# A change to a kernel

A Trainium2 kernel in raw Bass. Each change is traced through the code before it is run; then its result is given, and at the end why.

## The inputs

From the reference program:

~~~python
D_MODEL = 1024
BATCH = 1
SEQ = 512
DEPTH = 2
N_MIXERS = 2
N_POOL_LAYERS = (DEPTH + 1) // 2
N_ATTN_LAYERS = DEPTH // 2
POOL_WINDOWS = (2, 4, 8, 16)
N_POOL_GROUPS = len(POOL_WINDOWS)
POOL_GC = D_MODEL // N_POOL_GROUPS
HEAD_DIM = 64
N_HEADS = D_MODEL // HEAD_DIM
N_KV_HEADS = 4
N_GROUPS = N_HEADS // N_KV_HEADS
WINDOW = 128
BLOCK = 128
QKV_DIM = (N_HEADS + 2 * N_KV_HEADS) * HEAD_DIM
D_FF = 2816
CONV_W = 3
RMS_EPS = 1e-6
DEPTH_2 = 1
N_MIXERS_2 = 4
D_FF_2 = 4 * D_MODEL
CONV_KERNEL = 31
SHORT_CONV = 3
FOX_HEADS = 16
FOX_HEAD_DIM = D_MODEL // FOX_HEADS
Q_BLOCK = 128
GLA_HEADS = 4
GLA_DK = D_MODEL // 2
GLA_DV = D_MODEL
GLA_DK_HEAD = GLA_DK // GLA_HEADS
GLA_DV_HEAD = GLA_DV // GLA_HEADS
GLA_GATE_RANK = 16
GLA_TAU = 16.0
GLA_CHUNK = 64
_drawn_inputs = setup_inputs
def setup_inputs(seed=0):
    out = dict(first_inputs(seed))
    for name, value in second_inputs(seed + 1).items():
        if name != "x":
            out[name + "_2"] = value
    return out
def setup_inputs(seed=0):
    import zlib
    import numpy as np
    out = dict(_drawn_inputs(seed))
    spreads = {}
    factors = {'attn_b_qkv': 3.691,
     'attn_sinks': 3.156,
     'ffn_conv_b': 3.04,
     'a_b_in_2': 4.511,
     'a_ln_b_2': 5.132,
     'a_b_out_2': 3.093}
    for name, (base, spread) in spreads.items():
        noise = np.random.default_rng([zlib.crc32(name.encode()), seed]).standard_normal(out[name].shape)
        drawn = base * np.exp(spread * noise) if base else spread * noise
        out[name] = jnp.asarray(drawn.astype(out[name].dtype))
    for name, factor in factors.items():
        out[name] = (out[name] * factor).astype(out[name].dtype)
    return out
~~~

## The kernel

This version passes the check below. Parts that the changes do not touch are left out, as marked.

~~~python
from contextlib import ExitStack
import numpy as np
import concourse.bass as bass
from concourse import mybir
F32 = mybir.dt.float32
F32R = mybir.dt.float32r
ALU = mybir.AluOpType
ACT = mybir.ActivationFunctionType
AX_X = mybir.AxisListType.X
P = 128
D = 1024
T = 512
C = D // P
NBLK = T // P
EPS = 1e-6
WINDOWS = (2, 4, 8, 16)
PAD = max(WINDOWS)
HEADS, KV, HD = 16, 4, 64
REP = HEADS // KV
FF_PAIRS = 2816 // P
# ... lines 21 to 40 stand in the diff
WARM = 10
LN_FILL = (1, 6, 11)
LN_UNITS = 3
BAND_BANKS = (4, 5, 6, 7, 2, 3, 4, 5)
KT = 8
MASKED = -1.0e30
OVERLAY = 17584
MIX_STEPS = 16
VEC_PARTS = [("pool_b", C), ("pool_scale", C), ("g_mix0", C), ("g_mix1", C), ("g_ffn0", C), ("g_ffn1", C),
             ("g_final", C), ("g_mix2", C), ("g_mlp2", C), ("b_qkv", 12), ("b_in", 2 * C), ("conv_b", C),
             ("ln_g", C), ("ln_b", C), ("b_out", C), ("sinks", HEADS), ("glu", 2 * FF_PAIRS * 8),
             ("conv_w", C * TAPS)]
VEC = {}
# ... lines 54 to 58 left out
CST_DIST, CST_INV, CST_ID = 0, 2 * P, 2 * P + PAD
CST_COLS = CST_ID + P
# ... lines 61 to 63 left out
STEPS = [(pr, n, ih) for pr in range(2) for n in range(NBLK) for ih in range(2)]
# ... lines 65 to 76 left out
        self.unit, self.chain = unit, chain
        self.end_chain = chain + (2 * units if name == "pool" else units)
def plan(w):
    phases, unit, chain = {}, 0, 0
# ... lines 81 to 83 left out
        unit, chain = unit + units, ph.end_chain
    def add_mlp(kind, parts, per_part):
        order = [("up", 0)]
        for q in range(1, len(parts)):
            order += [("up", q), ("down", q - 1)]
        order.append(("down", len(parts) - 1))
        for what, q in order:
            if what == "up":
                add(f"{kind}_up{q}", w[f"{kind}_up{q}"], per_part * parts[q], C)
            else:
                add(f"{kind}_down{q}", w[f"{kind}_down{q}"], C, parts[q])
# ... lines 95 to 109 left out
def run(eng, step, n, peel_first=False, peel_last=False):
# ... lines 111 to 115 left out
    elif hi > lo:
# ... lines 117 to 120 left out
def build(nc, xT, vec_in, cst_in, w_in, out):
    ph, UNITS, CHAINS = plan(w_in)
    order = list(ph.values())
    with ExitStack() as ctx:
        def sb(name, shape, dt=F32, scope=ctx):
            return scope.enter_context(nc.sbuf_tensor(name, shape, dt))
# ... lines 127 to 132 left out
        with ExitStack() as own:
            ahi = sb("ahi", [P, 2, 8, T], F32R, own)
            alo = sb("alo", [P, 2, 8, T], F32R, own)
        with ExitStack() as own:
            zT = sb("zT", [P, 4, NBLK, 2 * P], F32, own)
            wg = sb("wg", [P, 4, 2, 2 * P], F32, own)
            near = sb("near", [P, 5, PAD + P + PAD], F32, own)
            mix = sb("mix", [P, 2, 4, P + PAD], F32, own)
            mixed = sb("mixed", [P, NBLK, 4, P + PAD], F32, own)
            zero = sb("zero", [P, T], F32R, own)
            pick = sb("pick", [P, NBLK, NBLK], F32, own)
            rms4 = sb("rms4", [P, NBLK], F32, own)
            rinv4 = sb("rinv4", [P, NBLK], F32, own)
        with ExitStack() as own:
            ohi = sb("ohi", [P, C, T], F32R, own)
        with ExitStack() as own:
            qkvT = sb("qkvT", [P, 12, T], F32, own)
            olo = sb("olo", [P, C, T], F32R, own)
            vt = sb("vt", [P, NBLK, 2, P], F32, own)
            prob = sb("prob", [P, 3, REP, 2 * P], F32, own)
            pT = sb("pT", [P, 2, 2, REP * P], F32, own)
            stat = sb("stat", [P, 6, NBLK * KV, REP], F32, own)
            pair_w = sb("pair_w", [P, SHIFTS, C * TAPS], F32, own)
            pair_id = sb("pair_id", [P, GROUP], F32, own)
        with ExitStack() as own:
            ylo = sb("ylo", [P, C, T], F32R, own)
            yhi = sb("yhi", [P, C, T], F32R, own)
        with ExitStack() as own:
            hv = sb("hv", [P, C, T], F32, own)
            hc = sb("hc", [P, HC, TAPS - 1 + T], F32, own)
            dg = sb("dg", [P, DIAGS, max(PE_TAPS) // SHIFTS, SHIFTS, GROUP], F32, own)
            tapped = sb("tapped", [P, PARTS, T], F32, own)
            shifted = sb("shifted", [P, 2, SHIFTS, max(PE_TAPS) - SHIFTS + T], F32, own)
        sb("overlay", [P, OVERLAY])
        res = sb("res", [P, C, T])
        raw = sb("raw", [P, SLOTS, KT * P])
        vec = sb("vec", [P, VEC_COLS])
        cst = sb("cst", [P, CST_COLS])
        ones = sb("ones", [P, P])
# ... lines 172 to 179 left out
        sq = sb("sq", [P, 2, T])
# ... lines 181 to 184 left out
        bank = [ctx.enter_context(nc.psum_tensor(f"bank{b}", [P, T], F32)) for b in range(8)]
        acc = bank[0:4]
        norm = bank[4:6]
# ... lines 188 to 201 left out
        xl_ready = sem("xl_ready")
# ... lines 203 to 247 left out
        pairs_loaded = sem("pairs_loaded")
        diag_ready = sem("diag_ready")
        conv_done = sem("conv_done")
# ... lines 251 to 257 left out
        stats_done = sem("stats_done")
# ... lines 259 to 289 left out
        def square_of(c):
            return sq[:, c] if c < 2 else tmp[:, c - 2] if c < 6 else gate[:, c - 6]
        on = slice(PAD, PAD + P + PAD)
# ... lines 293 to 300 left out
        pairs = acts = 0
        for name in ph:
            kind, _, part = name.rpartition("_up")
            if kind.startswith("ffn"):
                pair0[name], act0[name] = pairs, acts
                pairs, acts = pairs + FF_PARTS[int(part)], acts + FF_PARTS[int(part)]
            elif kind == "mlp":
                act0[name] = acts
                acts += MLP_PARTS[int(part)]
        def used(unit):
            return 2 * unit + 2 if isinstance(unit, int) and unit < 4 else unit + 5
        def is_added(unit):
            return isinstance(unit, int) and unit - ph["ain"].unit in ADDED
        def low_parts(unit):
            if isinstance(unit, int):
                return unit + 1 - sum(ph["ain"].unit + e <= unit for e in ADDED)
# ... lines 317 to 319 left out
        def wait_low(eng, unit, passed=0):
# ... lines 321 to 324 left out
        def passed(p):
            return len(ADDED) if p.unit > ph["aout"].unit else 0
# ... lines 327 to 330 left out
        def _(sp):
            def load(p, i, k):
                unit = p.unit + SLOTS * i + k
                if isinstance(unit, int) and unit < SLOTS:
                    free, at = None, unit - p.unit
                elif isinstance(i, int):
                    free, at = low_parts(unit - SLOTS), SLOTS * i + k
                else:
                    free, at = sp.snap(unit - SLOTS + 1 - passed(p)), sp.snap(SLOTS * i + k)
                if p.name == "ain":
                    at = at ^ 1
                src = p.weights[at] if isinstance(at, int) else \
                    p.weights[bass.ds(at, 1)].rearrange("o p n -> p (o n)")
                if is_added(unit - SLOTS):
                    sp.wait_ge(hi_done, unit - SLOTS + 1)
                elif free is not None:
                    sp.wait_ge(lo_done, free)
                sp.dma_start(raw[:, k, 0:p.tiles * P], src).then_inc(w_loaded[k], 16)
            def load_qkv(p, e):
                sp.wait_ge(lo_done, p.unit + e - SLOTS + 1)
                sp.dma_start(raw[:, e % SLOTS, :], p.weights[QKV_ORDER[e]]).then_inc(w_loaded[e % SLOTS], 16)
            def load_wo(p, e):
                kh, c = e // SLOTS, 2 * (e % SLOTS)
                sp.wait_ge(lo_done, p.unit + e - SLOTS + 1)
                sp.dma_start(raw[:, e % SLOTS, :].rearrange("p (c n) -> p c n", c=2),
                             p.weights[c:c + 2, :, 4 * kh * P:4 * (kh + 1) * P].rearrange("c p n -> p c n"))\
                    .then_inc(w_loaded[e % SLOTS], 16)
# ... lines 358 to 369 stand in the diff
                if c >= 2:
                    sp.wait_ge(conv_done, c - 1)
                for g in range(SHIFTS):
                    for s in range(SHIFTS):
                        sp.dma_start(shifted[s * GROUP:(s + 1) * GROUP, c % 2, g, 0:n],
                                     hc[g * GROUP:(g + 1) * GROUP, c % HC, s:s + n]).then_inc(hc_shifted[c % 2], 16)
            def load_conv_stage():
                ain, aout = ph["ain"], ph["aout"]
                shifts = {2 * c + KT - 2: c for c in range(C)}
                for n in range(ain.units + aout.units):
# ... lines 380 to 383 left out
            for p in order:
                if p.name == "ffn0_up0":
                    sp.wait_ge(x_in[3], 16)
                if p.name == "pool":
                    load(p, 0, 0)
                    sp.dma_start(res[:, 0:2, 2 * P:T], xT[:, 0:2, 2 * P:T]).then_inc(x_in[0], 16)
# ... lines 390 to 397 left out
                elif p.name == "ain":
                    load_conv_stage()
                elif p.name != "aout":
                    run(sp, lambda i: [load(p, i, k) for k in range(SLOTS)], p.units // SLOTS)
            last = ph["mlp_down3"]
            for c in range(C):
                sp.wait_ge(acc_free, last.chain + c + 1)
                sp.dma_start(out[:, c, :], res[:, c, :]).then_inc(stored, 16)
            sp.wait_ge(stored, 16 * C)
        @block.gpsimd
        def _(pool):
# ... lines 409 to 422 left out
            def add_squares(name):
                per = 2 if name == "ain" else 1
                for n in range(per * C):
                    which = n % 2 if name == "ain" else 0
                    x = (prod if name == "ain" and n // 2 % 2 else sq)[:, n % 2, :]
# ... lines 428 to 433 left out
            for s in range(len(STEPS)):
# ... lines 435 to 437 left out
                nc.gpsimd.tensor_tensor(a, a, stat[:, 5, s, :].rearrange("p (i o) -> p i o", o=1)
                                        .broadcast_to([P, REP, 2 * P - k0]), ALU.mult).then_inc(p_scaled, 1)
            for m in range(2 * C):
                at = slice(m // C * 2 * P, (m // C + 1) * 2 * P)
                pool.wait_ge(sq_ready, SQ["ffn1"] + m + 1)
                pool.wait_ge(ssum_ready, SS["ffn1"] + m + 1)
                nc.gpsimd.tensor_tensor(ssum[:, 0, at], ssum[:, 0, at], sq[:, m % 2, at], ALU.add)\
                    .then_inc(ssum_ready, 1)
            add_squares("ain")
            def add_low(e):
                weights = ph["ain"].weights[e ^ 1] if e < 2 * C else ph["aout"].weights[e - 2 * C]
                pool.wait_ge(low_negated, ADDED.index(e) + 1)
# ... lines 450 to 469 left out
        def _(pe):
# ... lines 471 to 474 left out
            def chain(p, i, k, hi, lo):
# ... lines 476 to 478 left out
                for t in range(p.tiles):
                    w = slice(t * P, (t + 1) * P)
                    mm = three(acc[k][:], whi[:, k, w], wlo[:, k, w], hi[:, t, :], lo[:, t, :],
                               t == 0, t == p.tiles - 1)
                mm.then_inc(chain_done, 1)
            def first_chains(name, norm_name, n=2):
# ... lines 485 to 487 left out
                for t in range(C):
# ... lines 489 to 494 left out
                    for k in range(n):
                        mm = three(acc[k][:], whi[:, k, w], wlo[:, k, w], xh[:, t, :], xl[:, t, :],
                                   t == 0, t == C - 1)
                        if t == C - 1:
                            mm.then_inc(chain_done, 1)
# ... lines 500 to 530 left out
            def project_pooled(g):
# ... lines 532 to 536 left out
                for h in range(2):
# ... lines 538 to 542 left out
                    for e in range(2):
                        b = 2 * h + e
                        for t in range(2):
                            mm = nc.tensor.matmul(acc[n % 4][:, e * 2 * P:(e + 1) * 2 * P],
                                                  res[:, 2 * g + t, b * P:(b + 1) * P], wg[:, g, t, :],
                                                  start=(t == 0), stop=(t == 1))
                    mm.then_inc(chain_done, 1)
            def token_sums():
                pe.wait_ge(all_summed, 1)
                for b in range(NBLK):
                    mm = nc.tensor.matmul(norm[0][:, 0:NBLK], square_of(4)[:, b * P:(b + 1) * P], pick[:, b, :],
                                          start=(b == 0), stop=(b == NBLK - 1))
                mm.then_inc(sqsum_done, 1)
            def window_mean(c):
# ... lines 557 to 565 left out
                for b in range(NBLK):
                    n = min(P + WINDOWS[g] - 1, T - b * P)
                    mm = nc.tensor.matmul(bank[BAND_BANKS[c]][:, b * P:b * P + n], zT[:, g, b, w], mixed[:, b, g, 0:n],
                                          start=False, stop=(b == NBLK - 1))
                mm.then_inc(mean_ready, 1)
# ... lines 571 to 586 left out
            def scores(s):
# ... lines 588 to 592 left out
                for i in range(2):
                    for half in range(2):
                        rows = slice(HD * half, HD * (half + 1))
                        mm = nc.tensor.matmul(acc[2 + half][:, i * 2 * P + k0:(i + 1) * 2 * P],
# ... lines 597 to 599 left out
                mm.then_inc(scores_done, 1)
            def transposes(s):
# ... lines 602 to 605 left out
                for b in range(keys(n) // P, 2):
                    for j in range(REP):
                        mm = nc.tensor.transpose(bank[4 + b][:, j * P:(j + 1) * P],
                                                 prob[:, s % 3, j, b * P:(b + 1) * P], ident)
                mm.then_inc(pT_done, 1)
            def values(s):
# ... lines 612 to 617 left out
                for half in range(2):
                    for b in range(b0, 2):
                        for i in range(2):
                            j = 2 * half + i
                            mm = nc.tensor.matmul(bank[6][HD * i:HD * (i + 1), half * P:(half + 1) * P],
                                                  vt[:, n - 1 + b, pr, HD * half:HD * (half + 1)],
                                                  pT[:, s % 2, b, j * P:(j + 1) * P], start=(b == b0), stop=(b == 1))
                mm.then_inc(pv_done, 1)
            def value_transposes(pr):
# ... lines 627 to 629 left out
                for n in range(NBLK):
                    mm = nc.tensor.transpose(bank[7][:, n * P:(n + 1) * P],
                                             qkvT[:, 10 + pr, n * P:(n + 1) * P], ident)
                mm.then_inc(vT_done, 1)
            def qkv_tile(x):
                u, t = FIRST_UNITS + x // C, x % C
                k, w = u % SLOTS, slice(t * P, (t + 1) * P)
# ... lines 637 to 639 left out
                mm = three(acc[u % 2][:], whi[:, k, w], wlo[:, k, w], xh[:, t, :], xl[:, t, :], t == 0, t == C - 1)
                if t == C - 1:
                    mm.then_inc(chain_done, 1)
            def wo_tile(x):
# ... lines 644 to 646 left out
                k, tok_ = unit % SLOTS, slice(th * 2 * P, (th + 1) * 2 * P)
                w = slice((4 * (c % 2) + t) * P, (4 * (c % 2) + t + 1) * P)
                last_pass = kh == 1 and th == 1
                at = acc[j % 2 + 2 * (last_pass and c % 4 >= 2)]
                if t == 0:
# ... lines 652 to 655 left out
                    elif last_pass and c in (2, 3):
# ... lines 657 to 659 left out
                mm = three(at[:, 0:2 * P], whi[:, k, w], wlo[:, k, w], ohi[:, 4 * kh + t, tok_],
                           olo[:, 4 * kh + t, tok_], t == 0, t == 3)
                if t == 3:
                    mm.then_inc(chain_done if wo_unit_end(j) else wo_done, 1)
# ... lines 664 to 671 left out
            last = len(STEPS) - 1
# ... lines 673 to 679 left out
            for s in range(last + 4):
                if s == 0:
                    dense(s)
                if 0 <= s - 2 <= last:
# ... lines 684 to 686 left out
                if s <= last:
# ... lines 688 to 697 left out
            def convolve(c):
                b = c % 2
                pe.wait_ge(hc_shifted[b], 16 * SHIFTS * SHIFTS * (c // 2 + 1))
                pe.wait_ge(diag_ready, c + 1)
                if c >= 2:
                    pe.wait_ge(hv_ready, c - 1)
                pairs = PE_TAPS[c] // SHIFTS
                for q in range(pairs):
                    for g in range(SHIFTS):
                        mm = nc.tensor.matmul(bank[6 + b][g * GROUP:(g + 1) * GROUP, :], dg[:, c % DIAGS, q, g, :],
                                              shifted[:, b, g, SHIFTS * q:SHIFTS * q + T],
                                              start=(q == 0), stop=(q == pairs - 1))
                mm.then_inc(conv_done, 1)
            def statistics(c):
                if c == 0:
# ... lines 713 to 722 stand in the diff
                for k in (2 * (c % 2), 2 * (c % 2) + 1) if c else ():
                    chain(p, c // 2, k, xh, xl)
                if c >= 1:
                    convolve(c - 1)
                if c >= 3:
                    statistics(c - 3)
            convolve(C - 1)
            for c in range(C - 3, C):
                statistics(c)
            def fill(n):
                for _ in range(n):
                    nc.tensor.matmul(acc[3][:, 0:P], ones[:], ones[:], start=True, stop=True)
            p = ph["aout"]
            pe.wait_ge(acc_free, p.chain)
# ... lines 737 to 744 stand in the diff
                pe.wait_ge(spread_ready, j + 1)
                for b in range(NBLK):
                    mm = nc.tensor.matmul(bank[6 + j][:, b * P:(b + 1) * P], ones[:], spread[:, b * P:(b + 1) * P],
                                          start=True, stop=True)
                mm.then_inc(spread_done, 1)
            fill(LN_FILL[2])
            for k in range(LN_UNITS):
                wait_low(pe, p.unit + k)
            for t in range(C):
                w = slice(t * P, (t + 1) * P)
# ... lines 755 to 759 left out
                for k in range(LN_UNITS):
                    mm = nc.tensor.matmul(acc[k][:], whi[:, k, w], ylo[:, t, :], start=False, stop=(t == C - 1))
                    if t == C - 1:
                        mm.then_inc(chain_done, 1)
# ... lines 764 to 767 left out
        def _(act):
            def split_hi(base, i, k, tiles=KT):
                if isinstance(i, int) and base + SLOTS * i + k >= UNITS:
                    return
                s, unit = k % SLOTS, base + SLOTS * i + k
                act.wait_ge(w_loaded[s], loads(base, i, k))
                if not (isinstance(unit, int) and unit < SLOTS):
                    act.wait_ge(chain_done, used(unit - SLOTS))
                nc.scalar.activation(whi[:, s, 0:tiles * P], raw[:, s, 0:tiles * P], ACT.Copy)\
                    .then_inc(hi_done, 1)
            def prepare(name, c, buf, reads_done):
# ... lines 779 to 786 left out
                nc.scalar.activation(row(xh, c), row(res, c), ACT.Copy, scale=gain).then_inc(xh_ready, 1)
                if name == "ain":
                    x = prod if buf else sq
                    nc.scalar.activation(x[:, 0, :], row(res, c), ACT.Square).then_inc(sq_ready, 1)
                    nc.scalar.activation(x[:, 1, :], row(res, c), ACT.Square, scale=v("g_final", c))\
                        .then_inc(sq_ready, 1)
                else:
                    nc.scalar.activation(sq[:, buf, :], row(res, c), ACT.Square).then_inc(sq_ready, 1)
            def root(name, which=0):
                act.wait_ge(norm_done, ND[name] + 1)
                nc.scalar.activation(rms[:], norm[which][:], ACT.Sqrt, scale=1.0 / D, bias=eps[:, 0:1])\
                    .then_inc(rms_ready, 1)
            def finish(name, norm_name, reads_done):
                p = ph[name]
                def step(i):
                    for k in range(SLOTS):
                        if not (name == "aout" and isinstance(i, int) and i == 0 and k == 0):
                            split_hi(p.unit, i, k + AHEAD)
# ... lines 805 to 807 left out
            def plain(name, peel_last=False):
                p = ph[name]
                run(act, lambda i: [split_hi(p.unit, i, k + AHEAD) for k in range(SLOTS)], p.units // SLOTS,
                    peel_last=peel_last)
            def ffn_up(name, layer, buf, first, buffer_free):
                p = ph[name]
                pair_base, act_base, q0 = pair0[name], act0[name], pair0[name] % FF_PAIRS
                def step(i):
                    for b in range(2):
                        pair = pair_base + 2 * i + b
                        for j in range(2):
                            k = 2 * b + j
                            split_hi(p.unit, i, k + AHEAD)
# ... lines 821 to 825 left out
                            nc.scalar.activation(tmp[:, k, :], u[:, k, 2:2 + T], ACT.Identity,
                                                 scale=col(vec, par + 2), bias=col(vec, par + 3))\
# ... lines 828 to 864 left out
            act.dma_start(vec[:, 0:head], vec_in[:, 0:head]).then_inc(head_loaded, 16)
            act.dma_start(res[:, 0:2, 0:2 * P], xT[:, 0:2, 0:2 * P]).then_inc(x_half, 16)
            for q in range(4):
                if q:
                    act.dma_start(res[:, 2 * q:2 * q + 2, :], xT[:, 2 * q:2 * q + 2, :]).then_inc(x_in[q], 16)
                if q == 1:
                    act.dma_start(cst[:], cst_in).then_inc(cst_loaded, 16)
            act.dma_start(vec[:, head:], vec_in[:, head:]).then_inc(vec_loaded, 16)
# ... lines 873 to 882 left out
            def weigh_pooled(g):
                act.wait_ge(w_loaded[g], 16)
                nc.scalar.activation(wg[:, g, 0, :].rearrange("p (o n) -> p o n", o=2),
                                     raw[:, g, 0:4 * P].rearrange("p (o t n) -> p o t n", o=2, t=2)[:, :, 0, :],
                                     ACT.Copy, scale=v("g_mix0", 2 * g)).then_inc(hi_done, 1)
# ... lines 888 to 891 left out
            def evict_pooled(n):
# ... lines 893 to 895 left out
                nc.scalar.activation(zT[:, g, 2 * h:2 * h + 2, :], acc[n % 4][:].rearrange("p (b d) -> p b d", b=2),
                                     ACT.Copy).then_inc(acc_free, 1)
# ... lines 898 to 925 left out
            for c in range(C):
# ... lines 927 to 930 left out
                if c == 4:
                    split_hi(0, 0, 6)
# ... lines 933 to 935 left out
            def qkv_out(u):
                m = QKV_ORDER[u]
                act.wait_ge(acc_free, p.chain + u + 1)
                if m < C:
                    act.wait_ge(q_scales, 2)
                    nc.scalar.activation(row(qkvT, m), tmp[:, u % SLOTS, :], ACT.Identity, bias=qb[:, m:m + 1],
                                         scale=qs[:, m:m + 1]).then_inc(qkv_ready, 1)
# ... lines 943 to 945 left out
            def copy_v(pr):
                act.wait_ge(vT_done, pr + 1)
                nc.scalar.activation(vt[:, :, pr, :], bank[7][:].rearrange("p (n d) -> p n d", n=NBLK),
                                     ACT.Copy).then_inc(v_ready, 1)
# ... lines 950 to 957 left out
            def copy_pT(s):
# ... lines 959 to 962 left out
                for b in range(b0, 2):
                    last = nc.scalar.activation(pT[:, s % 2, b, :], bank[4 + b][:], ACT.Copy)
                last.then_inc(pT_ready, 1)
            def out_hi(s):
                act.wait_ge(pv_done, s + 1)
                nc.scalar.activation(o_at(ohi, s), bank[6][:, 0:2 * P].rearrange("p (j q) -> p j q", j=2), ACT.Copy)\
                    .then_inc(o_hi, 1)
            def prepare_half(m):
                th, c = divmod(m, C)
                at = slice(th * 2 * P, (th + 1) * 2 * P)
# ... lines 973 to 975 left out
                nc.scalar.activation(xh[:, c, at], res[:, c, at], ACT.Copy, scale=v("g_ffn1", c)).then_inc(xh_ready, 1)
                nc.scalar.activation(sq[:, m % 2, at], res[:, c, at], ACT.Square).then_inc(sq_ready, 1)
            last = len(STEPS) - 1
            act.wait_ge(vec_loaded, 16)
            act.wait_ge(cst_loaded, 16)
            for m in range(FIRST_UNITS):
                split_hi(p.unit, 0, m + AHEAD)
# ... lines 983 to 987 left out
            for s in range(last + 4):
                if s in QKV_OUT_SLOT:
                    qkv_out(QKV_OUT_SLOT[s])
                if 0 <= s - 2 <= last:
# ... lines 992 to 996 left out
                for m in SPLIT_SLOT.get(s, ()):
                    split_hi(p.unit, 0, m)
                if s <= last:
                    exps(s)
                if s >= HALF_SLOT:
                    prepare_half(2 * (s - HALF_SLOT))
                    prepare_half(2 * (s - HALF_SLOT) + 1)
            for m in range(2 * (last + 4 - HALF_SLOT), 2 * C):
                if m in (C + 1, C + 3, C + 5):
                    split_hi(wo.unit, 0, C + (m - C) // 2)
# ... lines 1007 to 1025 stand in the diff
                    if n >= PARTS:
                        m = n - PARTS
                        cm = next(j for j in range(C) if m < sum(POOL_TAPS[:j + 1]))
                        act.wait_ge(tapped_steps, sum(POOL_TAPS[:cm]) - cm + max(m - sum(POOL_TAPS[:cm]), 1))
                    tap = PE_TAPS[c] + k
                    nc.scalar.activation(tapped[:, n % PARTS, :], hc[:, c % HC, tap:tap + T], ACT.Identity,
                                         scale=v("conv_w", c * TAPS + tap),
                                         bias=v("conv_b", c) if k == 0 else 0.0).then_inc(tapped_ready, 1)
            nc.scalar.activation(eps[:, 3:4], eps[:, 0:1], ACT.Sqrt)
            def negate_high(e):
                act.wait_ge(hi_done, p.unit + e + 1)
                nc.scalar.activation(wlo[:, e % SLOTS, :], whi[:, e % SLOTS, :].bitcast(F32), ACT.Copy, scale=-1.0)\
                    .then_inc(low_negated, 1)
            def square(c):
                act.wait_ge(hv_ready, c + 1)
                if c >= 2:
                    act.wait_ge(stats_done, c - 1)
                nc.scalar.activation(sq[:, c % 2, :], hv[:, c, :], ACT.Square).then_inc(hv_squared, 1)
            def sigmoid(c):
                act.wait_ge(acc_free, p.chain + 2 * c + 1)
                nc.scalar.activation(gate[:, c % 2, :], tmp[:, 2 * (c % 2), :], ACT.Sigmoid,
                                     bias=v("b_in", C + c)).then_inc(sig_ready, 1)
            split_hi(p.unit, 0, AHEAD)
            act.wait_ge(rinv_ready, 6)
            nc.scalar.activation(rms[:], rinv[:], ACT.Sqrt, scale=1.0 / D, bias=eps[:, 1:2])\
# ... lines 1051 to 1057 stand in the diff
                act.wait_ge(hc_ready, c + 2)
# ... lines 1059 to 1088 stand in the diff
                        negate_high(2 * c + e + AHEAD)
            nc.scalar.activation(eps[:, 4:5], eps[:, 0:1], ACT.Sqrt)
            square(C - 2)
            square(C - 1)
            act.wait_ge(stats_done, C)
            nc.scalar.activation(token_sums_of, norm[0][:], ACT.Copy).then_inc(sums_out, 1)
            act.wait_ge(moments, 4)
            nc.scalar.activation(rms[:, 4 * NBLK:5 * NBLK], rms[:, 3 * NBLK:4 * NBLK], ACT.Sqrt).then_inc(rms_ready, 1)
            nc.scalar.activation(eps[:, 4:5], eps[:, 0:1], ACT.Silu)
            for c in range(C):
                act.wait_ge(ln_scaled, c + 1)
                nc.scalar.activation(hv[:, c, :], hv[:, c, :], ACT.Silu, scale=v("ln_g", c), bias=v("ln_b", c))\
                    .then_inc(ln_silu, 1)
                act.wait_ge(ln_silu, c + 1)
                nc.scalar.activation(yhi[:, c, :], hv[:, c, :], ACT.Copy).then_inc(ln_hi, 1)
# ... lines 1104 to 1106 left out
        def _(dve):
# ... lines 1108 to 1115 left out
            def prepare(name, c):
                gain = col(gfm, c) if name == "ain" else v(GAIN[name], c)
                dve.wait_ge(xh_ready, X[name] + c + 1)
                V.scalar_tensor_tensor(row(xl, c), row(res, c), gain, row(xh, c).bitcast(F32),
                                       op0=ALU.mult, op1=ALU.subtract).then_inc(xl_ready, 1)
# ... lines 1121 to 1130 left out
            def finish(name, norm_name, out_bias=None):
                p = ph[name]
                def step(i):
                    for k in range(SLOTS):
                        c = SLOTS * i + k
                        if out_bias:
                            V.scalar_tensor_tensor(row(res, c), row(res, c), v("g_final", c), r1[:],
                                                   op0=ALU.mult, op1=ALU.mult).then_inc(x2_ready, 1)
# ... lines 1139 to 1144 left out
                        if not (name == "aout" and isinstance(i, int) and i == 0 and k == 0):
                            split_lo(p.unit, i, k + AHEAD)
                        prepare(norm_name, c)
                run(dve, step, C // SLOTS, peel_first=(name == "aout"))
            def plain_down(name, peel_last=False):
                p = ph[name]
                def step(i):
                    for k in range(SLOTS):
                        split_lo(p.unit, i, k + AHEAD)
                        add_residual(p, i, k)
                run(dve, step, C // SLOTS, peel_last=peel_last)
            def ffn_up(name, layer, buf, first, rinv_count):
                p = ph[name]
                pair_base, act_base, q0 = pair0[name], act0[name], pair0[name] % FF_PAIRS
                def step(i):
                    for b in range(2):
                        pair = pair_base + 2 * i + b
                        par = VEC["glu"] + ((layer * FF_PAIRS + q0) * 2 + 2 * b) * 4 + 16 * i
                        split_lo(p.unit, i, 2 * b + AHEAD)
                        if first and isinstance(i, int) and i == 0 and b == 0:
                            invert(first, rinv_count)
                        for j in range(2):
                            k = 2 * b + j
                            dve.wait_ge(chain_done, p.chain + SLOTS * i + k + 1)
                            V.tensor_tensor(u[:, k, 2:2 + T], acc[k][:], rinv[:], ALU.mult).then_inc(acc_free, 1)
                        for shift, done, before in ((1, tap1_done, tap2_done), (0, tap0_done, tap1_done)):
                            for j in range(2):
                                k = 2 * b + j
                                dve.wait_ge(before, 2 * pair + j + 1)
                                V.scalar_tensor_tensor(tmp[:, k, :], u[:, k, shift:shift + T],
                                                       col(vec, par + 4 * j + shift), tmp[:, k, :],
                                                       op0=ALU.mult, op1=ALU.add).then_inc(done, 1)
# ... lines 1177 to 1185 left out
            def mlp_up(name, buf, first, rinv_count):
                p, act_base = ph[name], act0[name]
                def step(i):
                    for k in range(SLOTS):
# ... lines 1190 to 1194 left out
                        V.tensor_tensor(u[:, k, 2:2 + T], acc[k][:], rinv[:], ALU.mult).then_inc(acc_free, 1)
                        dve.wait_ge(acc_free, p.chain + SLOTS * i + k + 1)
                        V.scalar_tensor_tensor(tmp[:, k, :], u[:, k, 2:2 + T], 0.0, u[:, k, 2:2 + T],
                                               op0=ALU.max, op1=ALU.mult).then_inc(prod_ready, 1)
# ... lines 1199 to 1237 left out
            V.tensor_tensor(gfm[:], vec[:, VEC["g_final"]:VEC["g_final"] + C],
                            vec[:, VEC["g_mix2"]:VEC["g_mix2"] + C], ALU.mult).then_inc(setup, 1)
            def weigh_pooled(g):
                dve.wait_ge(hi_done, g + 1)
                V.tensor_scalar(wg[:, g, 1, :].rearrange("p (o n) -> p o n", o=2),
                                raw[:, g, 0:4 * P].rearrange("p (o t n) -> p o t n", o=2, t=2)[:, :, 1, :],
                                v("g_mix0", 2 * g + 1), None, ALU.mult).then_inc(lo_done, 1)
# ... lines 1245 to 1253 left out
            def window_weights():
                dve.wait_ge(near_steps, 6)
                for g, win in enumerate(WINDOWS):
                    V.scalar_tensor_tensor(mix[:, 0, g, :], near[:, g + 1, on], 1.0 / win, near[:, 0, on],
                                           op0=ALU.mult, op1=ALU.subtract).then_inc(mix_steps, 1)
                for g, win in enumerate(WINDOWS):
                    e = win - 1
                    V.tensor_tensor(mix[:, 1, g, 0:e], near[:, g + 1, PAD:PAD + e], cst[:, CST_INV:CST_INV + e],
                                    ALU.mult).then_inc(mix_steps, 1)
# ... lines 1263 to 1268 left out
            def weigh_mixed(b):
                V.tensor_scalar(mixed[:, b], mix[:, 0], rinv4[:, b:b + 1], None, ALU.mult).then_inc(mixed_dve, 1)
            def add_pooled(c):
                dve.wait_ge(mean_ready, c + 1)
                dve.wait_ge(res_biased, c + 1)
                V.scalar_tensor_tensor(res[:, c, :], bank[BAND_BANKS[c]][:], v("pool_scale", c), res[:, c, :],
                                       op0=ALU.mult, op1=ALU.add).then_inc(pooled, 1)
# ... lines 1276 to 1308 left out
            def qkv_evict(u):
# ... lines 1310 to 1312 left out
                V.tensor_tensor(tmp[:, u % SLOTS, :], acc[u % SLOTS if u < FIRST_UNITS else u % 2][:], rinv[:],
                                ALU.mult).then_inc(acc_free, 1)
            def front(s):
# ... lines 1316 to 1329 left out
                at = VEC["sinks"] + 8 * pr
                sinks = vec[:, at:at + 8].rearrange("p (h i) -> p h i", h=2)[:, :, 2 * ih:2 * ih + 2]
                V.tensor_scalar(stat[:, 1, s, :], stat[:, 0, s, :], -1.0, None, ALU.mult).then_inc(max_steps, 1)
# ... lines 1333 to 1343 left out
            def prepare_half(m):
                th, c = divmod(m, C)
                at = slice(th * 2 * P, (th + 1) * 2 * P)
                dve.wait_ge(xh_ready, X["ffn1"] + m + 1)
                V.scalar_tensor_tensor(xl[:, c, at], res[:, c, at], v("g_ffn1", c), xh[:, c, at].bitcast(F32),
                                       op0=ALU.mult, op1=ALU.subtract).then_inc(xl_ready, 1)
            def wo_add(j):
# ... lines 1351 to 1355 left out
                at = acc[j % 2 + 2 * (kh == 1 and th == 1 and c % 4 >= 2)]
                half = res[:, c, th * 2 * P:(th + 1) * 2 * P]
                V.tensor_tensor(half, at[:, 0:2 * P], half, ALU.add)\
                    .then_inc(acc_free if wo_unit_end(j) else wo_free, 1)
            last = len(STEPS) - 1
# ... lines 1361 to 1363 left out
            V.tensor_tensor(qb[:], vec[:, VEC["b_qkv"]:VEC["b_qkv"] + C], qs[:], ALU.mult)\
                .then_inc(q_scales, 1)
            for m in range(FIRST_UNITS):
                split_lo(p.unit, 0, m + AHEAD)
# ... lines 1368 to 1370 left out
            for s in range(last + 4):
# ... lines 1372 to 1375 left out
                if 0 <= s - 1 <= last:
                    denominators(s - 1)
                if s <= last:
# ... lines 1379 to 1390 left out
            wo_add(2 * (last + 3 - WO_SLOT) + 1)
            for m in range(2 * (last + 4 - HALF_SLOT), 2 * C):
# ... lines 1393 to 1399 left out
            V.memset(hc[:, :, 0:TAPS - 1], 0.0).then_inc(hc_ready, 1)
            def own_taps(c):
                return range(PE_TAPS[c] + POOL_TAPS[c], TAPS - LATE_TAPS[c])
            def late_taps(c):
                return range(TAPS - LATE_TAPS[c], TAPS)
            def own_tap(c, n, k):
                x, w = hc[:, c % HC, k:k + T], v("conv_w", c * TAPS + k)
                if n == 0:
                    V.tensor_scalar(taps[:], x, w, None, ALU.mult).then_inc(tap_steps, 1)
                    return
                dve.wait_ge(tap_steps, sum(len(own_taps(j)) for j in range(c)) + n)
                V.scalar_tensor_tensor(hv[:, c, :] if n == len(own_taps(c)) - 1 else taps[:], x, w, taps[:],
                                       op0=ALU.mult, op1=ALU.add).then_inc(tap_steps, 1)
            def late_tap(c, n, k):
                x, w, at = hc[:, c % HC, k:k + T], v("conv_w", c * TAPS + k), bank[6 + c % 2][:]
                if n == 0:
                    dve.wait_ge(conv_done, c + 1)
# ... lines 1417 to 1422 stand in the diff
                if own_taps(c):
                    dve.wait_ge(tap_steps, sum(len(own_taps(j)) for j in range(c + 1)))
                    V.tensor_tensor(hv[:, c, :], part, hv[:, c, :], ALU.add).then_inc(own_added, 1)
                    part = hv[:, c, :]
                    dve.wait_ge(own_added, sum(1 for j in range(c + 1) if own_taps(j)))
                dve.wait_ge(late_steps, sum(LATE_TAPS[:c + 1]))
                dve.wait_ge(conv_done, c + 1)
                V.tensor_tensor(hv[:, c, :], bank[6 + c % 2][:], part, ALU.add).then_inc(hv_ready, 1)
            def evict(c, j):
# ... lines 1432 to 1435 left out
                V.tensor_tensor(taps[:] if j else tmp[:, k, :], acc[k][:], rinv[:], ALU.mult).then_inc(acc_free, 1)
            def gated(c):
# ... lines 1438 to 1440 left out
                if c >= HC:
                    dve.wait_ge(tapped_ready, sum(POOL_TAPS[:c - HC + 1]))
                    dve.wait_ge(conv_done, c - HC + 1)
                V.scalar_tensor_tensor(hc[:, c % HC, TAPS - 1:TAPS - 1 + T], taps[:], v("b_in", c),
                                       gate[:, c % 2, :], op0=ALU.add, op1=ALU.mult).then_inc(hc_ready, 1)
                dve.wait_ge(hc_ready, c + 2)
            for c in range(C):
                if c == 0:
                    split_lo(p.unit, 0, AHEAD)
                    dve.wait_ge(norm_done, ND["ain"] + 2)
                    V.tensor_scalar(rinv[:], norm[0][:], EPS, None, ALU.mult).then_inc(rinv_ready, 1)
                    dve.wait_ge(rinv_ready, 5)
                    V.tensor_tensor(rinv[:], norm[1][:], rinv[:], ALU.add).then_inc(rinv_ready, 1)
                    V.memset(ssum[:], 0.0).then_inc(ssum_ready, 1)
                    dve.wait_ge(rms_ready, RR["ain"] + 1)
                    V.reciprocal(rinv[:], rms[:]).then_inc(rinv_ready, 1)
                    dve.wait_ge(rinv_ready, 7)
# ... lines 1458 to 1463 stand in the diff
                split_at = [next(n for n in range(rounds) if issued[n] >= m) for m in (1, 5)]
                gate_at = next((n for n in range(rounds) if issued[n] >= GATE_AT), rounds - 1)
                gated_at = next((n for n in range(rounds) if issued[n] >= LAST_GATED), rounds - 1)
                for n in range(rounds):
                    for j in range(2):
                        if n == split_at[j] and c < C - 1 and (c or j) and 2 * c + j + AHEAD not in ADDED:
                            split_lo(p.unit, 0, 2 * c + j + AHEAD)
                    if n == gate_at and c < C - 1:
                        evict(c + 1, 0)
                    if n == gated_at and c == C - 2:
                        gated(C - 1)
                    if n < len(own):
                        own_tap(c, n, own[n])
                    if 0 <= n - LATE_START[c] < len(late):
                        late_tap(c - 1, n - LATE_START[c], late[n - LATE_START[c]])
# ... lines 1479 to 1483 left out
            def low(c):
                dve.wait_ge(ln_hi, c + 1)
                V.tensor_tensor(ylo[:, c, :], hv[:, c, :], yhi[:, c, :].bitcast(F32), ALU.subtract)\
                    .then_inc(ln_lo, 1)
            def spread_out(at, e):
                V.tensor_tensor(at.rearrange("p (b q) -> p b q", b=NBLK),
                                ident.rearrange("p (o q) -> p o q", o=1).broadcast_to([P, NBLK, P]),
                                rinv[:, e:e + NBLK].rearrange("p (b o) -> p b o", o=1).broadcast_to([P, NBLK, P]),
                                ALU.mult).then_inc(spread_ready, 1)
            sums = norm[1][:, 0:2 * NBLK].rearrange("p (b s) -> p s b", s=2)
            mean, mean_sq, var, safe, std = (rms[:, e * NBLK:(e + 1) * NBLK] for e in range(5))
            dve.wait_ge(sqsum_done, 2)
            V.tensor_scalar(mean, sums[:, 0, :], 1.0 / D, None, ALU.mult).then_inc(moments, 1)
            dve.wait_ge(moments, 1)
            V.tensor_tensor(mean_sq, mean, mean, ALU.mult).then_inc(moments, 1)
            dve.wait_ge(moments, 2)
            V.scalar_tensor_tensor(var, sums[:, 1, :], 1.0 / D, mean_sq, op0=ALU.mult, op1=ALU.subtract)\
# ... lines 1501 to 1507 left out
            V.scalar_tensor_tensor(rinv[:, NBLK:2 * NBLK], mean, -1.0, rinv[:, 0:NBLK],
                                   op0=ALU.mult, op1=ALU.mult).then_inc(moments, 1)
            dve.wait_ge(moments, 5)
            spread_out(offsets_on_diagonal, NBLK)
            for c in range(C):
                dve.wait_ge(spread_done, 1)
                V.tensor_tensor(hv[:, c, :], bank[6][:], hv[:, c, :], ALU.mult).then_inc(ln_mult, 1)
                dve.wait_ge(spread_done, 2)
                dve.wait_ge(ln_mult, c + 1)
                V.tensor_tensor(hv[:, c, :], bank[7][:], hv[:, c, :], ALU.add).then_inc(ln_scaled, 1)
# ... lines 1518 to 1527 left out
def kernel(**inputs):
# ... lines 1529 to 1534 left out
    for layer in range(2):
        wi = a["ffn_w_in"][layer].reshape(D, 2, FF_PAIRS, P).transpose(0, 2, 1, 3).reshape(D, -1)
        at = 0
        for q, n in enumerate(FF_PARTS):
            w[f"ffn{layer}_up{q}"] = _units(wi[:, 2 * at * P:2 * (at + n) * P])
            w[f"ffn{layer}_down{q}"] = _units(a["ffn_w_out"][layer][at * P:(at + n) * P])
# ... lines 1541 to 1551 left out
    at = 0
# ... lines 1553 to 1558 left out
    parts = {
# ... lines 1560 to 1572 left out
    cst = np.ascontiguousarray(np.concatenate([near, inv, np.eye(P, dtype=np.float32)], axis=1))
# ... lines 1574 to 1582 left out
~~~

## The check

Each version is built for the chip and then run in the instruction-level simulator with its race detector on. The run must end, and the outputs must be finite and agree with the reference within bounds. A version can fail by a data race, a semaphore race, a deadlock, NaN or inf, wrong values, a read of memory that it has not written, or a refusal by the build. The simulator fills memory that was never written with NaN and refuses most reads of bytes that still belong to an earlier tile. The race detector takes semaphore waits and drains, with what follows from them, as order. Queue order serves between TensorE's matmuls and transposes, except in the row-tile case below; on another engine it does not order a compute instruction's write after an earlier compute instruction's read, whatever the distance. It also counts as data races, when nothing orders them, two engines on one PSUM bank and 32-partition quadrant, reads included; two matmuls from different row tiles of one tiling mode into one bank and quadrant; and two Pool instructions in which different Q7 cores both read or both write the same 16 partitions, the cores being counted from each operand's start partition. A wait on an engine's compute instruction covers its earlier compute instructions. Most reads of SBUF or PSUM bytes last written under another tensor's name are refused, padding included.

## Change 1, to the kernel above

~~~diff
--- before.py
+++ after.py
@@ -21,20 +21,20 @@
 FF_PARTS = (8, 8, 6)
 MLP_PARTS = (8, 8, 8, 8)
 TAPS = 31
-PE_TAPS = (8, 6, 6, 4, 6, 6, 14, 18)
-SHIFTS = 2
+PE_TAPS = (8, 8, 8, 8, 8, 12, 24, 16)
+SHIFTS = 4
 GROUP = P // SHIFTS
 GATE_AT = 8
 DIAGS = 3
-POOL_TAPS = (11, 10, 9, 9, 9, 9, 8, 7)
-LATE_TAPS = (0, 6, 8, 11, 11, 12, 4, 0)
-LATE_START = (2, 2, 2, 0, 0, 0, 0, 4)
+POOL_TAPS = (10, 9, 9, 8, 8, 8, 7, 7)
+LATE_TAPS = (2, 4, 6, 9, 11, 9, 0, 0)
+LATE_START = (2, 2, 2, 0, 0, 0, 0, 0)
 PARTS = 9
-LAST_DIAGS = 5
+GATE_PRODUCTS = 6
 HC = 3
-LAST_GATED = 14
-LOW_AT = {6: (0, 8), 7: (0, 10), 8: (1, 5), 9: (1, 7), 10: (2, 5), 11: (2, 7), 12: (3, 6), 13: (3, 8), 14: (4, 6),
-          15: (4, 8), 16: (5, 7), 17: (7, 3), 18: (7, 6), 19: (7, 6)}
+LAST_GATED = 9
+LOW_AT = {6: (0, 7), 7: (0, 9), 8: (1, 5), 9: (1, 7), 10: (2, 5), 11: (2, 7), 12: (3, 5), 13: (3, 7), 14: (4, 5),
+          15: (4, 7), 16: (5, 6), 17: (7, 3), 18: (7, 6), 19: (7, 6)}
 ADDED = tuple(LOW_AT)
 SLOTS = 4
 AHEAD = 3
@@ -358,12 +358,11 @@
             def load_pairs():
                 w, i = VEC["conv_w"], CST_ID
                 for s in range(SHIFTS):
-                    rows = slice(s * GROUP, (s + 1) * GROUP)
+                    rows, n = slice(s * GROUP, (s + 1) * GROUP), C * TAPS - s
                     sp.dma_start(pair_id[rows, :], cst_in[0:GROUP, i:i + GROUP]).then_inc(pairs_loaded, 16)
-                    for g in range(SHIFTS):
-                        n = C * TAPS - s
-                        sp.dma_start(pair_w[rows, g, 0:n], vec_in[g * GROUP:(g + 1) * GROUP, w + s:w + s + n])\
-                            .then_inc(pairs_loaded, 16)
+                    sp.dma_start(pair_w[rows, :, 0:n],
+                                 vec_in[:, w + s:w + s + n].rearrange("(g p) n -> p g n", g=SHIFTS))\
+                        .then_inc(pairs_loaded, 16)
             def shift_hc(c):
                 n = PE_TAPS[c] - SHIFTS + T
                 sp.wait_ge(hc_ready, c + 2)
@@ -713,10 +712,12 @@
                     pe.wait_ge(rms_ready, RR["ain"] + 2)
                 pe.wait_ge(hv_ready, c + 1)
                 pe.wait_ge(hv_squared, c + 1)
-                nc.tensor.matmul(norm[0][0:GROUP, :], ones[:, 0:GROUP], hv[:, c, :],
-                                 start=(c == 0), stop=(c == C - 1))
-                nc.tensor.matmul(norm[0][GROUP:P, :], ones[:, 0:GROUP], sq[:, c % 2, :],
-                                 start=(c == 0), stop=(c == C - 1)).then_inc(stats_done, 1)
+                for j, x in enumerate((hv[:, c, :], sq[:, c % 2, :])):
+                    for h in range(2):
+                        rows, at = slice((2 * j + h) * GROUP, (2 * j + h + 1) * GROUP), slice(h * T // 2, (h + 1) * T // 2)
+                        mm = nc.tensor.matmul(norm[0][rows, at], ones[:, 0:GROUP], x[:, at],
+                                              start=(c == 0), stop=(c == C - 1))
+                mm.then_inc(stats_done, 1)
             for c in range(C):
                 if c == 0:
                     first_chains("ain", "ain")
@@ -737,8 +738,9 @@
             fill(LN_FILL[0])
             pe.wait_ge(sums_out, 1)
             for b in range(NBLK):
+                i = CST_ID + GROUP * (b // 2)
                 mm = nc.tensor.matmul(norm[1][:, 2 * b:2 * b + 2], token_sums_of[:, b * P:(b + 1) * P],
-                                      cst[:, CST_ID:CST_ID + P:GROUP], start=True, stop=True)
+                                      cst[:, i:CST_ID + P:2 * GROUP], start=True, stop=True)
             mm.then_inc(sqsum_done, 1)
             fill(LN_FILL[1])
             for j, spread in enumerate((scales_on_diagonal, offsets_on_diagonal)):
@@ -1007,19 +1009,6 @@
                 prepare_half(m)
             feed_forward("ffn1", FF_PARTS, 1, "ain")
             p = ph["ain"]
-            def diagonals(c, part=0, parts=1):
-                if c >= DIAGS and part == 0:
-                    act.wait_ge(conv_done, c - DIAGS + 1)
-                if c == 0:
-                    act.wait_ge(pairs_loaded, 16 * SHIFTS * (SHIFTS + 1))
-                pairs = PE_TAPS[c] // SHIFTS
-                for q in range(part * pairs // parts, (part + 1) * pairs // parts):
-                    e = c * TAPS + SHIFTS * q
-                    for g in range(SHIFTS):
-                        last = nc.scalar.activation(dg[:, c % DIAGS, q, g, :], pair_id[:], ACT.Copy,
-                                                    scale=pair_w[:, g, e:e + 1])
-                if part == parts - 1:
-                    last.then_inc(diag_ready, 1)
             def products(c, ks):
                 for k in ks:
                     n = sum(POOL_TAPS[:c]) + k
@@ -1051,7 +1040,6 @@
                 .then_inc(rms_ready, 1)
             nc.scalar.activation(r1[:], norm[0][:], ACT.Sqrt, scale=1.0 / D, bias=eps[:, 0:1])\
                 .then_inc(rms_ready, 1)
-            diagonals(0)
             sigmoid(0)
             split_hi(p.unit, 0, AHEAD + 1)
             for c in range(C):
@@ -1059,30 +1047,22 @@
                 products(c, range(2))
                 if 2 <= c < C - 1:
                     square(c - 2)
-                products(c, range(2, LAST_DIAGS))
                 if c + 1 == C - 1:
-                    diagonals(c + 1, 0, 2)
-                    products(c, range(LAST_DIAGS, LAST_DIAGS + 1))
+                    products(c, range(2, GATE_PRODUCTS))
                     sigmoid(c + 1)
-                    products(c, range(LAST_DIAGS + 1, POOL_TAPS[c]))
+                    products(c, range(GATE_PRODUCTS, POOL_TAPS[c]))
                 else:
-                    products(c, range(LAST_DIAGS, POOL_TAPS[c]))
-                if c < C - 1:
-                    if c < C - 2:
-                        e = 2 * (c + AHEAD) - (c == 0)
+                    products(c, range(2, POOL_TAPS[c]))
+                if c < C - 2:
+                    e = 2 * (c + AHEAD) - (c == 0)
+                    split_hi(p.unit, 0, e)
+                    sigmoid(c + 1)
+                    if e in ADDED:
+                        negate_high(e)
+                    for e in range(2 * (c + AHEAD) + (c > 0), min(2 * (c + AHEAD) + 2, 2 * C + 1)):
                         split_hi(p.unit, 0, e)
-                        sigmoid(c + 1)
-                        if e in ADDED:
-                            negate_high(e)
-                    if c + 1 == C - 1:
-                        diagonals(c + 1, 1, 2)
-                    else:
-                        diagonals(c + 1)
-                    if c < C - 2:
-                        for e in range(2 * (c + AHEAD) + (c > 0), min(2 * (c + AHEAD) + 2, 2 * C + 1)):
-                            split_hi(p.unit, 0, e)
-                            negate_high(e)
-                else:
+                        negate_high(e)
+                elif c == C - 1:
                     square(c - 2)
                     for e in range(3):
                         split_hi(p.unit, 0, 2 * c + e + AHEAD)
@@ -1417,6 +1397,16 @@
                 else:
                     dve.wait_ge(late_steps, sum(LATE_TAPS[:c]) + n)
                 V.scalar_tensor_tensor(at, x, w, at, op0=ALU.mult, op1=ALU.add).then_inc(late_steps, 1)
+            def diagonals(c):
+                if c >= DIAGS:
+                    dve.wait_ge(conv_done, c - DIAGS + 1)
+                if c == 0:
+                    dve.wait_ge(pairs_loaded, 16 * 2 * SHIFTS)
+                n, e = PE_TAPS[c] // SHIFTS, c * TAPS
+                V.tensor_tensor(dg[:, c % DIAGS, 0:n], pair_id[:].rearrange("p (q g n) -> p q g n", q=1, g=1)
+                                .broadcast_to([P, n, SHIFTS, GROUP]),
+                                pair_w[:, :, e:e + PE_TAPS[c]:SHIFTS].rearrange("p g (q n) -> p q g n", n=1)
+                                .broadcast_to([P, n, SHIFTS, GROUP]), ALU.mult).then_inc(diag_ready, 1)
             def collect(c):
                 part = prod[:, c % 2, :]
                 dve.wait_ge(tapped_steps, sum(POOL_TAPS[:c + 1]) - c - 1)
@@ -1458,6 +1448,10 @@
                     evict(0, 0)
                 if c < C - 1:
                     gated(c)
+                if c == 0:
+                    diagonals(0)
+                if c < C - 1:
+                    diagonals(c + 1)
                 own, late = own_taps(c), late_taps(c - 1) if c else []
                 rounds = max(len(own), LATE_START[c] + len(late))
                 issued = [min(n, len(own)) + min(max(n - LATE_START[c], 0), len(late)) for n in range(rounds)]
~~~

### Trace

**Step 1. The hunks, in order.**
- Constants: SHIFTS 2→4, so GROUP 64→32. PE_TAPS, POOL_TAPS, LATE_TAPS, LATE_START, LAST_GATED and LOW_AT get new values. These size `dg`, `shifted`, `pair_w` and `pair_id`. `OVERLAY = 17584` is unchanged.
- `load_pairs`: one 3-D DMA per shift replaces SHIFTS DMAs. It touches `pair_w` and `pairs_loaded`.
- `statistics`: four matmuls into the four quadrants of `norm[0]`, each over half of the columns.
- Token sums: the identity columns are picked with step 64, starting at 0 or 32.
- ACT: `diagonals` is removed, together with its waits on `conv_done` and `pairs_loaded`. The order of products and splits does not change.
- DVE: `diagonals` is added as one `tensor_tensor`, called after `gated`. It touches `dg`, `pair_id`, `pair_w` and `diag_ready`.

**Step 2. Tap counts.** PE + POOL + LATE per chunk is 20, 21, 23, 25, 27, 29, 31, 23, leaving 11, 10, 8, 6, 4, 2, 0, 8 own taps. For c=6 `own_taps` is empty. `collect` skips its block under `if own_taps(c)`, and `part` stays the pool's sum. With c=6 the late taps of c=5 give 9 rounds, and `issued` is 0..8. `split_at` finds 1 and 5. `gated_at` asks for 9 and falls back to `rounds - 1` = 8. With c=7 `issued` reaches 7, so `split_at` resolves. The generators do not run dry.

**Step 3. `load_pairs` count and contents.** Two DMAs per s over four values of s give 8·16 = 128. The wait is `16 * 2 * SHIFTS` = 128, so it agrees. Partition s·32+p of `pair_w[:, g, e]` holds weight e+s of channel 32g+p. The largest e read is 7·31+12 = 229, below n = 245 at s=3. The destination takes its partitions from dim 0 alone, and the regrouping is on the DRAM side. This closes.

**Step 4. DVE `diagonals` operands.** For c=0, n = 2. `pair_id` [128,32] is broadcast to [128,2,4,32]. `pair_w[:, :, 0:8:4]` is [128,4,2], rearranged to [128,2,4,1] and broadcast. The output `dg[:, 0, 0:2]` is [128,2,4,32]. Both SBUF inputs start at partition 0, so the different-quadrant hang described in the Trainium skill, "VectorE: DVE Perf Modes", does not arise. For c=3, reuse of `dg` slot 0 waits on `conv_done` ≥ 1. PE waits on `diag_ready` ≥ c+1. The product is the same as before. Legal.

**Step 5. Statistics layout.** j=0 writes quadrants 0 and 1 with the sums of columns 0:256 and 256:512; j=1 does the same in quadrants 2 and 3 for the squares. Each group has its own quadrant, and the skill page "PSUM — Partial Sum Buffer" has `first_mm` clear bits by bank and quadrant, so the four groups do not disturb one another. For b=0,1, i is CST_ID and the step picks rows 0 and 64; for b=2,3 it picks rows 32 and 96. That matches the halves. ACT copies all of `norm[0]`, including columns that these matmuls leave alone. `r1`'s `ACT.Sqrt` read the whole of `norm[0]` earlier, so those columns hold finite values, and the selected rows and columns are all fresh.

**Step 6. Does the overlay still hold its tenants?** Sizes are in fp32 per partition. Each `with ExitStack() as own` scope is released before the next opens, and `sb("overlay", [P, OVERLAY])` then claims the base for 17584 words, followed by `res`.

The scope with `pair_w`:
- qkvT 12·512 = 6144
- olo 4096, running total 10240
- vt 4·2·128 = 1024, total 11264
- prob 3·4·256 = 3072, total 14336
- pT 2·2·512 = 2048, total 16384
- stat 6·16·4 = 384, total 16768
- pair_w was 2·248 = 496 and is now 4·248 = 992, total 17760
- pair_id was 64 and is now 32, total 17792

Formerly the total was 17328, inside 17584. Now it is 17792, or 71168 bytes against 70336: 832 bytes too many. The scope closes before `overlay` is claimed, so no space check fires on the printed lines. `pair_w` words 816..991 and all of `pair_id` lie at 17584..17791, which is `res[:, 0, 0:208]`. Lines 127 to 132 are left out, but they precede all the scopes and would shift every tenant alike.

**Step 7. Does the `hv` scope also reach the pair tables?** hv 4096, hc 3·542 = 1626 (5722), dg 3·6·4·32 = 2304 (8026), tapped 9·512 = 4608 (12634), shifted 2·4·532 = 4256 (16890). The old total was 15898, below `pair_w` at 16768. The new one passes it by at least 122 words. `shifted[:, 1, 3, :]` starts at about 12634 + 7·532 = 16358, so its last columns, from about 410 on, lie on about `pair_w[:, 0, 0:122]`.

**Step 8. Is the second overlap ordered by luck?** `shift_hc(1)` waits only for `hc_ready` ≥ 3, meaning the memset, `gated(0)` and `gated(1)`. It then writes 516 columns, so at least `pair_w[:, 0, 0:106]` is overwritten. On DVE, `gated(1)` is followed by `diagonals(2)`, which reads `pair_w[:, g, 62:70:4]`, so words 62 and 66 of g=0. `diagonals(2)` needs only `pairs_loaded`, waited for earlier, and takes no wait on `hc_shifted`; the DMA takes none on `diag_ready` there. Both spring from `gated(1)` and nothing orders them: a race on every schedule. `diagonals(3)` would read words 93 and 97 next, also covered. Should the DMA land first, the same read meets bytes written under `shifted`.

**Step 9. Is the first overlap met earlier?** `res[:, 0]` is live from the input DMA to `out[:, 0, :]`. The call of `load_pairs` is in left-out lines. The only printed wait on `pairs_loaded` is the one in `diagonals(0)`. If the load is issued before the `ain` stage, as the placement above `ahi`/`alo` (16384 words) allows, then the adds and gains over `res[:, 0]` in `wo_add`, `prepare_half` or the ffn1 stages may run beside that DMA with nothing that orders the two, which would again be a race. If it is ordered, a later `res` read meets `pair_w` bytes and is refused, and the residual would be wrong.

**Step 10. Remaining places.** `convolve` waits for 16·4·4·(c//2+1) increments, and `shift_hc` issues 16 DMAs per chunk: they agree. Its quadrant outputs use K=128, so there are no differing row tiles. The removed ACT block's waits both reappear on DVE.

**Step 11. Weighing.** Arithmetic, counts and operand shapes hold. The overlay does not: the tables run 208 words into `res`, and `shifted` runs at least 122 words into `pair_w`. The second collision is unordered whatever the hidden lines say, and the first very probably is too. The forecast is a data race; the nearest rival is a refused read of another tensor's bytes.

Verdict before the run: it fails with a data race (chance of passing: 4 in 100).

### Result

The version failed with a data race.

~~~text
RaceCondition: Single-core race (core 0)
WRITE(pair_id) without proper synchronization with prior op READ(res) which is DVE instruction #338, but this WRITE is only synchronized with DVE instructions through #337. The current op is SDMA packets on HWDGE queue of SP (qSPDynamicHW) engines 0,1,2,3,4,5,6,7,8,9,10,11,12,13,14,15 (#73 on engine 0).
Prior Instruction I-10002 : DVE TensorScalarPtr out=[dt.float32r@xl_set:R[DVE_tmp_10000][[4096, 128], [1, 512]]] in=[dt.float32@res_set:R[DVE_tmp_9991][[4096, 128], [1, 512]], dt.float32@vec_set:R[DVE_tmp_10007][[748, 128], [1, 1]], dt.float32@xh_set:R[DVE_tmp_10009][[4096, 128], [1, 512]]] op0=AluOpType.mult reverse0=False op1=AluOpType.subtract reverse1=False apply_transpose=False is_tensor_scalar_addr=False is_scalar_tensor_tensor=True is_tensor_tensor_scan=False negate_second_output=False  update:S[xl_ready]++1
Current Instruction I-334 :  SP DMACopy out=[dt.float32@pair_id_set:[[32, 32], [1, 32]]] in=[dt.float32@cst_in_set+272:[[400, 32], [1, 32]]] queue=qSPDynamicHW mode=Copy oob_is_err=True cce_op=AluOpType.bypass single_packet=False ant_dge_precooked=True  update:S[pairs_loaded]+=16
~~~

## Trying a fix

Step 6 found it: `WRITE(pair_id)` meets `READ(res)` because `pair_id` lies at words 17760 to 17791, past `OVERLAY = 17584`; DVE #338 is the `res` read, covered only through #337. Step 7's overlap of `shifted` with `pair_w` needs the same cure: smaller tables, placed after `shifted`.

~~~diff
--- before.py
+++ after.py
@@ -153,6 +153,4 @@
             pT = sb("pT", [P, 2, 2, REP * P], F32, own)
             stat = sb("stat", [P, 6, NBLK * KV, REP], F32, own)
-            pair_w = sb("pair_w", [P, SHIFTS, C * TAPS], F32, own)
-            pair_id = sb("pair_id", [P, GROUP], F32, own)
         with ExitStack() as own:
             ylo = sb("ylo", [P, C, T], F32R, own)
@@ -164,4 +162,6 @@
             tapped = sb("tapped", [P, PARTS, T], F32, own)
             shifted = sb("shifted", [P, 2, SHIFTS, max(PE_TAPS) - SHIFTS + T], F32, own)
+            pair_w = sb("pair_w", [P, SHIFTS, sum(PE_TAPS)], F32, own)
+            pair_id = sb("pair_id", [P, GROUP], F32, own)
         sb("overlay", [P, OVERLAY])
         res = sb("res", [P, C, T])
@@ -359,9 +359,11 @@
                 w, i = VEC["conv_w"], CST_ID
                 for s in range(SHIFTS):
-                    rows, n = slice(s * GROUP, (s + 1) * GROUP), C * TAPS - s
+                    rows = slice(s * GROUP, (s + 1) * GROUP)
                     sp.dma_start(pair_id[rows, :], cst_in[0:GROUP, i:i + GROUP]).then_inc(pairs_loaded, 16)
-                    sp.dma_start(pair_w[rows, :, 0:n],
-                                 vec_in[:, w + s:w + s + n].rearrange("(g p) n -> p g n", g=SHIFTS))\
-                        .then_inc(pairs_loaded, 16)
+                    for c in range(C):
+                        e, at, n = sum(PE_TAPS[:c]), w + c * TAPS + s, PE_TAPS[c]
+                        sp.dma_start(pair_w[rows, :, e:e + n],
+                                     vec_in[:, at:at + n].rearrange("(g p) n -> p g n", g=SHIFTS))\
+                            .then_inc(pairs_loaded, 16)
             def shift_hc(c):
                 n = PE_TAPS[c] - SHIFTS + T
@@ -1402,6 +1404,6 @@
                     dve.wait_ge(conv_done, c - DIAGS + 1)
                 if c == 0:
-                    dve.wait_ge(pairs_loaded, 16 * 2 * SHIFTS)
-                n, e = PE_TAPS[c] // SHIFTS, c * TAPS
+                    dve.wait_ge(pairs_loaded, 16 * SHIFTS * (C + 1))
+                n, e = PE_TAPS[c] // SHIFTS, sum(PE_TAPS[:c])
                 V.tensor_tensor(dg[:, c % DIAGS, 0:n], pair_id[:].rearrange("p (q g n) -> p q g n", q=1, g=1)
                                 .broadcast_to([P, n, SHIFTS, GROUP]),
~~~

`PE_TAPS` sums to 92, so `pair_w` takes 368 words and `pair_id` 32. After `shifted` at about 16890 they end at about 17290, above `stat` (16768) and inside 17584. Each shift now issues nine DMAs, 576 increments in all, matching the new wait. The packed offset serves load and read alike. What remains is a second fault hidden behind the first, perhaps in the new tap schedule or the left-out lines; a pass is the likelier end. Chance of passing: 77 in 100.

The patched version passed the check.

The run confirms that the packed layout builds, races nowhere in the check and gives right values; the patched version was not run on a chip. The patch cures both overlaps: `res` keeps its bytes, and the tables stand after `shifted` in one scope. It gives up the single weight load per shift, now eight, so 36 DMAs fill the tables instead of 8. The hunks of the patch were not tested one by one, and the collision of `shifted` with `pair_w` never showed in a run.

## Why change 1 failed

The rule that decides, as the message has it: a write needs order after another engine's earlier read of the same bytes, whatever names the tensors bear. Before the change the layout protected these lines: the tables ended at 16768 + 496 + 64 = 17328, below the end of the overlay. A chip would be harmed: the layout in the code puts identity and tap values over live residual columns, and a wait could not save them (not run).

The trace in hindsight. Step 6 decided it and holds; step 9 holds in that the first overlap is met before the `ain` stage, but not in the accesses that it named. The message settles step 9's doubt about the load's order. The reader is the `scalar_tensor_tensor` of `prepare`, the one that writes `xl`, where step 9 had named `wo_add`, `prepare_half` or the ffn1 stages as candidates; that step rested on the left-out call of `load_pairs`.

Step 8's second overlap is there on a recount: `shifted` ends at about 16890, `pair_w` began at 16768, and at least words 0 to 105 would be overwritten. "A race on every schedule" there, and "whatever the hidden lines say" in step 11, rest on the left-out lines of `load_conv_stage` that call `shift_hc`; no run reached that overlap. The patched version lacks it.

To carry over. When a change alters the shape of a tensor in a scope that is released before a hand-sized overlay is claimed, add up that scope in words against the overlay constant, and against the tensors of other scopes that are still live.
